# A change to a kernel

A Trainium2 kernel in Tile. Each change is traced through the code before it is run; then its result is given, and at the end why.

## The inputs

From the reference program:

~~~python
D_MODEL = 1024
BATCH = 1
SEQ = 1024
DEPTH = 1
CHUNK = 64
N_BRANCH = 3
BRANCH_WIDTH = D_MODEL // 2
POOL_WINDOWS = (2, 4, 8, 16)
N_POOL_GROUPS = len(POOL_WINDOWS)
POOL_GROUP = BRANCH_WIDTH // N_POOL_GROUPS
CONV_K = 3
SB_HEAD_DIM = 64
SB_HEADS = BRANCH_WIDTH // SB_HEAD_DIM
Q_BLOCK = 128
RMS_EPS = 1e-6
IN_SIZES = (BRANCH_WIDTH,) * 10 + (N_BRANCH * D_MODEL,)
N_IN = sum(IN_SIZES)
kernel_name = "hybrid_pool_conv_stickbreak_block"
_drawn_inputs = setup_inputs
def setup_inputs(seed: int = 0) -> dict:
    key = jax.random.key(seed)
    ks = jax.random.split(key, 10)
    f32 = jnp.float32
    x = jax.random.normal(ks[0], (BATCH, SEQ, D_MODEL), f32)
    pre_norm_g = 1.0 + 0.05 * jax.random.normal(ks[1], (DEPTH, D_MODEL), f32)
    w_in = jax.random.normal(ks[2], (DEPTH, D_MODEL, N_IN), f32) * D_MODEL ** -0.5
    pool_w = jax.random.normal(ks[3], (DEPTH, N_POOL_GROUPS, POOL_GROUP, POOL_GROUP), f32) * POOL_GROUP ** -0.5
    pool_scale = 1.0 + 0.1 * jax.random.normal(ks[4], (DEPTH, BRANCH_WIDTH), f32)
    conv_w = jax.random.normal(ks[5], (DEPTH, CONV_K, BRANCH_WIDTH), f32) * CONV_K ** -0.5
    conv_b = 0.01 * jax.random.normal(ks[6], (DEPTH, BRANCH_WIDTH), f32)
    w_branch = jax.random.normal(ks[7], (DEPTH, N_BRANCH, BRANCH_WIDTH, D_MODEL), f32) * BRANCH_WIDTH ** -0.5
    w_out = jax.random.normal(ks[8], (DEPTH, D_MODEL, D_MODEL), f32) * D_MODEL ** -0.5
    post_norm_g = 1.0 + 0.05 * jax.random.normal(ks[9], (DEPTH, D_MODEL), f32)
    return {"x": x, "pre_norm_g": pre_norm_g, "w_in": w_in, "pool_w": pool_w,
            "pool_scale": pool_scale, "conv_w": conv_w, "conv_b": conv_b,
            "w_branch": w_branch, "w_out": w_out, "post_norm_g": post_norm_g}
def setup_inputs(seed=0):
    import zlib
    import numpy as np
    out = dict(_drawn_inputs(seed))
    spreads = {}
    factors = {'conv_b': 8.0}
    for name, (base, spread) in spreads.items():
        noise = np.random.default_rng([zlib.crc32(name.encode()), seed]).standard_normal(out[name].shape)
        drawn = base * np.exp(spread * noise) if base else spread * noise
        out[name] = __import__('jax').numpy.asarray(drawn.astype(out[name].dtype))
    for name, factor in factors.items():
        out[name] = (out[name] * factor).astype(out[name].dtype)
    return out
~~~

## The kernel

This version passes the check below.

~~~python
from contextlib import ExitStack
import concourse.bass as bass
import concourse.tile as tile
from concourse import mybir
from concourse.masks import make_identity
from concourse._compat import with_exitstack
F32 = mybir.dt.float32
F32R = mybir.dt.float32r
AF = mybir.ActivationFunctionType
ALU = mybir.AluOpType
PSUM = bass.MemoryType.PSUM
P = 128
D = 1024
S = 1024
KB = D // P
HALF = 512
BW = 512
NB = BW // P
EPS = 1e-6
MASKED = -2.0 ** 60
WINDOWS = (2, 4, 8, 16)
PAD = 16
(POOL_V, POOL_G, CONV_X, CONV_GB, CONV_GC, CONV_G, SB_Q, SB_K, SB_V, SB_G, MERGE) = (4 * i for i in range(11))
HALVES = (slice(0, HALF), slice(HALF, S))
TOP, BOT = slice(0, 64), slice(64, P)
def f32(ap):
    return ap.bitcast(F32)
@with_exitstack
def hybrid_block_kernel(ctx, tc, x, g_pre, w_in, pool_w, pool_scale, conv_w, conv_b, w_branch, w_out, g_post, out):
    nc = tc.nc
    op = lambda name, bufs, **kw: ctx.enter_context(tc.tile_pool(name=name, bufs=bufs, **kw))
    const = op("const", 1)
    ps_g = op("ps_g", 3, space=PSUM)
    wraw = op("wraw", 3)
    wsp = op("wsp", 3)
    bigp = op("big", KB)
    def h_tiles(name):
        return [[bigp.tile([P, 4, HALF], F32R, tag="big", name=f"{name}{kh}_{t}") for t in range(2)] for kh in range(2)]
    hh, hl = h_tiles("hh"), h_tiles("hl")
    def block_halves(blocks):
        return [w_in[b, kh] for b in blocks for kh in range(2)]
    order = []
    for blocks in ([SB_K, SB_V], [SB_V + 1, SB_K + 1, SB_Q + 1], [SB_V + 2, SB_K + 2, SB_Q + 2],
                   [SB_G, SB_V + 3, SB_K + 3, SB_Q + 3], [SB_G + 1, SB_G + 2, SB_G + 3]):
        order += block_halves(blocks)
    ready = []
    def split(raw, hi, lo, eng):
        nc.scalar.copy(hi, raw)
        eng.tensor_tensor(out=lo, in0=raw, in1=f32(hi), op=ALU.subtract)
    def weight(raw, eng):
        hi = wsp.tile([P, HALF], F32R, tag="hi", name="w_hi")
        lo = wsp.tile([P, HALF], F32R, tag="lo", name="w_lo")
        split(raw, hi, lo, eng)
        return hi, lo
    def loaded(src, eng):
        raw = wraw.tile([P, HALF], F32, tag="raw", name="w_raw")
        nc.sync.dma_start(raw, src)
        return weight(raw, eng)
    def stationary():
        for n, src in enumerate(order):
            yield loaded(src, nc.vector if n < 4 else nc.gpsimd)
        first = plan[0][1]
        for kh in range(2):
            yield loaded(w_in[first[0], kh], nc.gpsimd)
        for d in range(KB):
            yield loaded(w_branch[2 * KB + d], nc.vector)
        for what, n in plan:
            if what == "branch":
                yield loaded(w_branch[n], nc.gpsimd)
            else:
                yield from pair_parts(n, n is first)
    source = stationary()
    def next_w(ahead=2):
        while len(ready) < 1 + ahead:
            got = next(source, None)
            if got is None:
                break
            ready.append(got)
        return ready.pop(0)
    plan = [("pair", (POOL_G + g, POOL_V + g)) for g in range(NB)]
    for c in range(NB):
        plan += [("pair", (CONV_X + c, CONV_GC + c)), ("pair", (CONV_GB + c, CONV_G + c))]
    for b in (2, 0, 1):
        for d in range(0, KB, 2):
            plan.append(("pair", (MERGE + b * KB + d, MERGE + b * KB + d + 1)))
            if b == 0 or b == 1 and d < 4:
                plan += [("branch", b * KB + d), ("branch", b * KB + d + 1)]
    plan += [("branch", KB + d) for d in range(4, KB)]
    held = {}
    def pair_parts(pair, first):
        a = {}
        for key, n, kh in (("11", pair[0], 0), ("21", pair[1], 0), ("22", pair[1], 1), ("12", pair[0], 1)):
            a[key] = held["raw"].tile([P, HALF], F32, tag="raw", name="s_raw")
            nc.sync.dma_start(a[key], w_in[n, kh])
        def total(a, b, how):
            o = held["sum"].tile([P, HALF], F32, tag="s", name="s")
            nc.vector.tensor_tensor(out=o, in0=a, in1=b, op=how)
            return o
        if not first:
            yield weight(a["11"], nc.gpsimd)
        s1 = total(a["21"], a["22"], ALU.add)
        s2 = total(s1, a["11"], ALU.subtract)
        yield weight(s2, nc.vector if first else nc.gpsimd)
        if not first:
            yield weight(a["12"], nc.gpsimd)
        yield weight(total(a["11"], a["21"], ALU.subtract), nc.gpsimd)
        yield weight(s1, nc.gpsimd)
        yield weight(a["22"], nc.gpsimd)
        yield weight(total(a["12"], s2, ALU.subtract), nc.gpsimd)
    expo = const.tile([P, 4], F32, name="expo")
    nc.gpsimd.memset(expo, -0.5)
    warm = const.tile([P, 1], F32, name="warm")
    nc.scalar.activation(warm, expo[:, 0:1], AF.Sigmoid)
    ident = const.tile([P, P], F32, name="ident")
    make_identity(nc, ident)
    ones = const.tile([P, 1], F32, name="ones")
    nc.gpsimd.memset(ones, 1.0)
    zeros = const.tile([P, 1], mybir.dt.bfloat16, name="zeros")
    ident_r = const.tile([P, P], F32R, name="ident_r")
    mask_r = const.tile([P, P], F32R, name="mask_r")
    pscale_sb = const.tile([P, NB], F32, name="pscale_sb")
    convw_sb = const.tile([P, NB, 3], F32, name="convw_sb")
    convb_sb = const.tile([P, NB], F32, name="convb_sb")
    rcnt = const.tile([P, 4, PAD], F32, name="rcnt")
    cnt = const.tile([P, PAD], F32, name="cnt")
    def load_small():
        nc.vector.memset(zeros, 0.0)
        nc.scalar.copy(ident_r, ident)
        future = wraw.tile([P, HALF], F32, tag="raw", name="future")[:, 0:P]
        nc.vector.memset(future, 0.0)
        nc.gpsimd.affine_select(out=future, in_=future, pattern=[[-1, P]], compare_op=ALU.is_gt, fill=MASKED, base=0,
                                channel_multiplier=1)
        nc.scalar.copy(mask_r, future)
        nc.sync.dma_start(pscale_sb, pool_scale)
        nc.sync.dma_start(convw_sb, conv_w)
        nc.sync.dma_start(convb_sb, conv_b)
        for t in range(PAD):
            nc.gpsimd.memset(cnt[:, t:t + 1], float(t + 1))
        for gi, w in enumerate(WINDOWS):
            nc.vector.tensor_scalar(out=rcnt[:, gi, :], in0=cnt, scalar1=float(w), scalar2=None, op0=ALU.min)
            nc.vector.reciprocal(out=rcnt[:, gi, :], in_=rcnt[:, gi, :])
    def half_block(ps, ws, t):
        n = 0
        for k in range(KB):
            hi, lo = ws[k // 4]
            a = slice(k % 4 * P, (k % 4 + 1) * P)
            for l, r in ((hi, hh), (hi, hl), (lo, hh)):
                nc.tensor.matmul(ps, l[:, a], r[k // 4][t][:, k % 4, :], start=(n == 0), stop=(n == 3 * KB - 1))
                n += 1
            yield k
    def block(post):
        ws = [next_w(), next_w()]
        for t in range(2):
            ps = ps_g.tile([P, HALF], F32, tag="g", name="g_ps")
            for k in half_block(ps, ws, t):
                if k == KB - 1:
                    post(t, ps)
                yield
    def run(gen):
        for _ in gen:
            pass
    def evict(o, ps, t):
        if t == 0:
            nc.scalar.copy(o, ps)
        else:
            nc.vector.tensor_copy(o, ps)
    def copy_into(o):
        return lambda t, ps: evict(o[:, HALVES[t]], ps, t)
    y_sb = []
    ysb_stack = ExitStack()
    ysb_pool = ysb_stack.enter_context(tc.tile_pool(name="ysb", bufs=4))
    qk_stack = ExitStack()
    qkp = qk_stack.enter_context(tc.tile_pool(name="qk", bufs=3))
    def tmp_tile():
        return qkp.tile([P, S], F32, tag="tmp", name="tmp", bufs=2)
    ops = {}
    def part(tag, name, **kw):
        return qkp.tile([P, S], F32R, tag=tag, name=name, **kw)
    def sub(o, a, b):
        nc.vector.tensor_tensor(out=o, in0=a, in1=f32(b), op=ALU.subtract)
    def k_parts(p):
        def post(t, ps):
            ts = HALVES[t]
            if t == 0:
                ops["k", p] = [(part("k", "khi"), part("kl", "klo", bufs=3)) for _ in range(2)]
            for side, other, (hi, lo) in zip((TOP, BOT), (BOT, TOP), ops["k", p]):
                nc.scalar.copy(hi[side, ts], ps[side, :])
                sub(lo[side, ts], ps[side, :], hi[side, ts])
                nc.scalar.copy(hi[other, ts], ps[side, :])
                nc.scalar.copy(lo[other, ts], f32(lo[side, ts]))
        return post
    def q_parts(p):
        def post(t, ps):
            ts = HALVES[t]
            if t == 0:
                ops["q", p] = [part("q", "qa"), part("q", "qb")]
            for side, other, q in zip((TOP, BOT), (BOT, TOP), ops["q", p]):
                nc.scalar.copy(q[side, ts], ps[side, :])
                sub(q[other, ts], ps[side, :], q[side, ts])
        return post
    with tc.tile_pool(name="xp", bufs=1) as xp, tc.tile_pool(name="ps_s", bufs=2, space=PSUM) as ps_s:
        g_bc = xp.tile([P, D], F32, tag="g", name="g_bc")
        nc.scalar.dma_start(g_bc, g_pre.broadcast_to([P, D]))
        xns = []
        def normed(i):
            xt = xp.tile([P, D], F32, tag="xt", name="xt", bufs=8)
            nc.sync.dma_start(xt, x[i * P:(i + 1) * P, :])
            junk = xp.tile([P, D], F32, tag="junk", name="junk")
            ssq = xp.tile([P, 1], F32, tag="ssq", name="ssq", bufs=4)
            nc.scalar.activation(junk, xt, AF.Square, accum_out=ssq)
            var = xp.tile([P, 1], F32, tag="var", name="var", bufs=4)
            nc.vector.tensor_scalar(out=var, in0=ssq, scalar1=1.0 / D, scalar2=EPS, op0=ALU.mult, op1=ALU.add)
            r = xp.tile([P, 1], F32, tag="rstd", name="rstd", bufs=4)
            nc.gpsimd.tensor_tensor(out=r, in0=var, in1=expo[:, 0:1], op=ALU.pow)
            nc.vector.scalar_tensor_tensor(out=xt, in0=xt, scalar=r, in1=g_bc, op0=ALU.mult, op1=ALU.mult)
            xns.append(xt)
        def transposed(i):
            ts = slice(i % 4 * P, (i % 4 + 1) * P)
            for kh in range(2):
                tp = ps_s.tile([P, 4, P], F32, tag="xtp", name="xtp", bufs=4)
                for j in range(4):
                    k = 4 * kh + j
                    nc.tensor.transpose(tp[:, j, :], xns[i][:, k * P:(k + 1) * P], ident)
                hi, lo = hh[kh][i // 4][:, :, ts], hl[kh][i // 4][:, :, ts]
                nc.scalar.copy(hi, tp)
                nc.vector.tensor_tensor(out=lo, in0=tp, in1=f32(hi), op=ALU.subtract)
        for i in range(4):
            normed(i)
        first_w = [next_w(0), next_w(0)]
        for i in range(4):
            transposed(i)
        for i in range(4, 8):
            normed(i)
        q_w = qkp.tile([P, 2, S], F32R, tag="vc", name="q_w", bufs=1)
        second_w = []
        for kh, ks in enumerate(HALVES):
            raw = wraw.tile([P, HALF], F32, tag="raw", name="w_raw")
            nc.sync.dma_start(raw, w_in[SB_Q, kh])
            split(raw, q_w[:, 0, ks], q_w[:, 1, ks], nc.gpsimd)
            second_w.append((q_w[:, 0, ks], q_w[:, 1, ks]))
        blocks = list(zip((first_w, second_w), (k_parts(0), q_parts(0))))
        for t in range(2):
            for ws, post in blocks:
                ps = ps_g.tile([P, HALF], F32, tag="g", name="g_ps")
                run(half_block(ps, ws, t))
                if t == 0 and post is blocks[0][1]:
                    for i in range(4, 8):
                        transposed(i)
                post(t, ps)
    load_small()
    def silu_block(s):
        def post(t, ps):
            nc.scalar.activation(s[:, HALVES[t]], ps, AF.Sigmoid)
            nc.vector.tensor_tensor(out=s[:, HALVES[t]], in0=ps, in1=s[:, HALVES[t]], op=ALU.mult)
        return block(post)
    with tc.tile_pool(name="au", bufs=3) as au, \
            tc.tile_pool(name="wt", bufs=3) as wtp, tc.tile_pool(name="ps_z", bufs=2, space=PSUM) as ps_z, \
            tc.tile_pool(name="ps_w", bufs=2, space=PSUM) as ps_w, \
            tc.tile_pool(name="ps_o", bufs=1, space=PSUM) as ps_o:
        def k_block(p):
            yield from block(k_parts(p))
        def q_block(p):
            yield from block(q_parts(p))
        def v_block(p):
            t = tmp_tile()
            yield from block(copy_into(t))
            ops["vt", p] = t
            if p == 0:
                v_split(0)
        def v_split(p):
            t = ops["vt", p]
            vc = qkp.tile([P, KB, 2, P], F32R, tag="vc", name="vc", bufs=1)
            for b in range(2):
                tp = ps_w.tile([P, 4, 2, 64], F32, tag="tp", name="tp")
                for j in range(4):
                    tok = (4 * b + j) * P
                    nc.tensor.transpose(tp[:, j].rearrange("p a b -> p (a b)"), t[:, tok:tok + P], ident)
                js = slice(4 * b, 4 * b + 4)
                for s in range(2):
                    h_at, l_at = (TOP, BOT) if s == 0 else (BOT, TOP)
                    nc.scalar.copy(vc[:, js, s, h_at], tp[:, :, s, :])
                    sub(vc[:, js, s, l_at], tp[:, :, s, :], vc[:, js, s, h_at])
            ops["v", p] = vc
        def g_block(p):
            s = tmp_tile()
            yield from silu_block(s)
            ops["g", p] = s
            if p < 3:
                nc.gpsimd.tensor_tensor(out=y_sb[p], in0=y_sb[p], in1=s, op=ALU.mult)
        def fillers(p):
            gens = ([v_block(0), v_block(1), k_block(1), q_block(1)], [v_block(2), k_block(2), q_block(2)],
                    [g_block(0), v_block(3), k_block(3), q_block(3)], [g_block(1), g_block(2), g_block(3)])[p]
            for g in gens:
                yield from g
        def logits(p, s, i):
            n = (i + 1) * P
            q = ops["q", p][s]
            k, kl = ops["k", p][s]
            qs = slice(i * P, n)
            sp = au.tile([P, S], F32, tag="sp", name="sp", bufs=4)
            sn = au.tile([P, S], F32, tag="sn", name="sn", bufs=2)
            mid = (i + 1) // 2 * P if n > HALF else 0
            for c0, c1 in ((mid, n), (0, mid)):
                if c0 == c1:
                    continue
                w = c1 - c0
                z = ps_z.tile([P, HALF], F32, tag="z", name="z")
                nc.tensor.matmul(z[:, :w], q[:, qs], k[:, c0:c1], start=True, stop=False)
                if c1 == n:
                    nc.tensor.matmul(z[:, w - P:w], ident_r, mask_r, start=False, stop=False)
                nc.tensor.matmul(z[:, :w], q[:, qs], kl[:, c0:c1], start=False, stop=True)
                nc.scalar.activation(sn[:, c0:c1], z[:, :w], AF.Sigmoid, scale=-0.125)
                nc.scalar.activation(sp[:, c0:c1], z[:, :w], AF.Sigmoid, scale=0.125)
            rev = sn[:, 0:n][:, ::-1]
            nc.vector.tensor_tensor_scan(out=rev, data0=rev, data1=zeros.to_broadcast([P, n]), initial=1.0, op0=ALU.mult,
                                         op1=ALU.max)
            nc.gpsimd.tensor_tensor(out=sp[:, 0:n - 1], in0=sp[:, 0:n - 1], in1=sn[:, 1:n], op=ALU.mult)
            ops["w", p, s, i] = sp
        def transposes(p, s, i):
            sp = ops.pop(("w", p, s, i))
            key = ("wt", p, s, i // 2)
            wh, wl = ops.setdefault(key, ([], []))
            qsub = slice((i % 2) * P, (i % 2) * P + P)
            for c, j0 in enumerate(range(0, i + 1, 4)):
                j1 = min(i + 1, j0 + 4)
                m = j1 - j0
                if c >= len(wh):
                    wh.append(wtp.tile([P, 4, 2 * P], F32R, tag="wh", name="wh"))
                    wl.append(wtp.tile([P, 4, 2 * P], F32R, tag="wl", name="wl"))
                tp = ps_w.tile([P, 4, P], F32, tag="tp", name="tp")
                for j in range(j0, j1):
                    nc.tensor.transpose(tp[:, j - j0, :], sp[:, j * P:(j + 1) * P], ident)
                nc.scalar.copy(wh[c][:, 0:m, qsub], tp[:, 0:m, :])
                sub(wl[c][:, 0:m, qsub], tp[:, 0:m, :], wh[c][:, 0:m, qsub])
        def values(p, s, i):
            wh, wl = ops.pop(("wt", p, s, i // 2))
            vc = ops["v", p]
            rows, other = (BOT, TOP) if s else (TOP, BOT)
            if len(y_sb) <= p:
                y_sb.append(ysb_pool.tile([P, S], F32, tag="ysb", name="ysb"))
            o = ps_o.tile([P, 2 * P], F32, tag="o", name="o")
            for j in range(i + 1):
                cs = slice(0, 2 * P) if j < i else slice(P, 2 * P)
                for wt in (wl, wh):
                    nc.tensor.matmul(o[:, cs], vc[:, j, s, :], wt[j // 4][:, j % 4, cs],
                                     start=(j == 0 and wt is wl), stop=(j == i and wt is wh))
            low = au.tile([P, 2 * P], F32, tag="low", name="low", bufs=2)
            nc.scalar.copy(low[rows, :], o[other, :])
            nc.vector.tensor_tensor(out=y_sb[p][rows, (i - 1) * P:(i + 1) * P], in0=o[rows, :], in1=low[rows, :], op=ALU.add)
        steps = [(p, s, i) for p in range(4) for s in range(2) for i in range(KB)]
        LAG = 3
        AHEAD = 6
        fill = None
        for n in range(len(steps) + LAG + 1):
            if n < len(steps):
                p, s, i = steps[n]
                at = 8 * s + i
                if at == 0:
                    if fill is not None:
                        run(fill)
                    fill = fillers(p)
                    total = (64, 48, 64, 48)[p]
                    used = AHEAD
                    for _ in range(AHEAD):
                        next(fill, None)
                logits(p, s, i)
            else:
                at = 15
            if p == 3:
                done = total * (8 * s + i + 1 + max(0, n - len(steps) + 1)) // (16 + LAG)
            else:
                done = total * (at + 1) // 16
            quota = max(0, done - used)
            used += quota
            for _ in range(quota // 2):
                next(fill, None)
            if 0 <= n - LAG < len(steps):
                transposes(*steps[n - LAG])
            for _ in range(quota - quota // 2):
                next(fill, None)
            m = n - LAG - 1
            if m >= 0 and steps[m][2] % 2 == 1:
                values(*steps[m])
                if steps[m][1:] == (1, KB - 1) and steps[m][0] < 3:
                    v_split(steps[m][0] + 1)
        run(fill)
        for ts in HALVES:
            nc.vector.tensor_tensor(out=y_sb[3][:, ts], in0=y_sb[3][:, ts], in1=ops["g", 3][:, ts], op=ALU.mult)
    qk_stack.close()
    def pool_of(name, bufs, **kw):
        stack = ExitStack()
        return stack.enter_context(tc.tile_pool(name=name, bufs=bufs, reuse_waits="tile", **kw)), stack.close
    dram = op("dram", 1, space=bass.MemoryType.DRAM)
    def kept(name, n):
        return [dram.tile([P, S], F32, tag=f"{name}{i}", name=f"{name}{i}") for i in range(n)]
    proj_d, gp_d, gc_d, yp_d, yc_d = kept("proj", KB), kept("gp", KB), kept("gc", KB), kept("yp", NB), kept("yc", NB)
    def split_y(y, pool):
        hi = pool.tile([P, S], F32R, tag="yhi", name="yhi")
        lo = pool.tile([P, S], F32R, tag="ylo", name="ylo")
        split(y, hi, lo, nc.vector)
        return hi, lo
    def branch_proj(ys, weights, post, banks):
        whi, wlo = weights
        for t in range(2):
            pp = banks.tile([P, HALF], F32, tag="pp", name="pp")
            n = 0
            for k in range(NB):
                a = slice(k * P, (k + 1) * P)
                yh, yl = ys[k]
                for l, r in ((wlo, yh), (whi, yl), (whi, yh)):
                    nc.tensor.matmul(pp, l[:, a], r[:, HALVES[t]], start=(n == 0), stop=(n == 3 * NB - 1))
                    n += 1
            post(HALVES[t], pp)
    ps_p = op("ps_p", 3, space=PSUM)
    tpool, close_t = pool_of("quarters", 6, side="right")
    (b11, b12), (b21, b22) = [[(hh[kh][t], hl[kh][t]) for t in range(2)] for kh in range(2)]
    def quarter(name):
        return tuple(tpool.tile([P, 4, HALF], F32R, tag="t", name=f"{name}{x}") for x in "hl")
    t1, t2, t3 = quarter("t1"), quarter("t2"), quarter("t3")
    t4 = b12
    stp, close_stp = pool_of("stp", 2, side="right")
    ysp, close_ysp = pool_of("ysp", 4, side="right")
    def build_quarters(j):
        def temp():
            return stp.tile([P, HALF], F32, tag="q", name="q", bufs=6)
        def whole(b):
            o = temp()
            nc.vector.tensor_tensor(out=o, in0=f32(b[0][:, j, :]), in1=f32(b[1][:, j, :]), op=ALU.add)
            return o
        def minus(a, b, q):
            o = temp()
            nc.vector.tensor_tensor(out=o, in0=a, in1=b, op=ALU.subtract)
            split(o, q[0][:, j, :], q[1][:, j, :], nc.vector)
            return o
        f12, f22 = whole(b12), whole(b22)
        d1 = minus(f12, whole(b11), t1)
        d2 = minus(f22, d1, t2)
        minus(f22, f12, t3)
        minus(whole(b21), d2, t4)
    def product(b):
        hi, lo = next_w()
        at_g = turn[0] % 5 < 3
        bank = ps_g.tile([P, HALF], F32, tag="g", name="g_ps") if at_g else held["q"].tile([P, HALF], F32, tag="q", name="q_ps")
        turn[0] += 1
        n = 0
        for j in range(4):
            a = slice(j * P, (j + 1) * P)
            for l, r in ((hi, b[0]), (hi, b[1]), (lo, b[0])):
                nc.tensor.matmul(bank, l[:, a], r[:, j, :], start=(n == 0), stop=(n == 11))
                n += 1
        return bank
    turn = [0]
    early = []
    early += [product(b11), product(b21)]
    y_parts = [split_y(y, ysp) for y in y_sb]
    ysb_stack.close()
    held["raw"] = op("sraw", 5, reuse_waits="tile")
    held["sum"] = op("ssum", 3, reuse_waits="tile")
    for d in range(KB):
        o = stp.tile([P, S], F32, tag="o", name="proj")
        branch_proj(y_parts, next_w(), lambda ts, pp: nc.scalar.copy(o[:, ts], pp), ps_p)
        nc.sync.dma_start(proj_d[d], o)
        if d % 2 == 0:
            build_quarters(d // 2)
    close_ysp()
    close_stp()
    tmps, close_tmps = pool_of("tmps", 1, side="right")
    held["q"] = op("ps_q", 2, space=PSUM, reuse_waits="tile")
    def run_pair(fin0, fin1, mid=None):
        m1, u2, u3 = [tmps.tile([P, HALF], F32, tag=t, name=t) for t in ("m1", "u2", "u3")]
        p1, p2 = early or (product(b11), None)
        nc.scalar.copy(m1, p1)
        if p2 is not None:
            fin0(0, p2, m1)
            early.clear()
        added(u2, product(t2), m1)
        if p2 is None:
            fin0(0, product(b21), m1)
        added(u3, product(t3), u2)
        m5 = product(t1)
        added(u2, m5, u2)
        fin1(1, m5, u3)
        fin1(0, product(t4), u3)
        if mid is not None:
            mid()
        fin0(1, product(b22), u2)
    def added(o, ps, add):
        nc.vector.tensor_tensor(out=o, in0=ps, in1=add, op=ALU.add)
    def copy_fin(o):
        return lambda t, ps, add: added(o[:, HALVES[t]], ps, add)
    def gate_fin(g):
        def fin(t, ps, add):
            o = g[:, HALVES[t]]
            added(o, ps, add)
            nc.scalar.activation(o, o, AF.Sigmoid)
        return fin
    def summed(ps, add):
        u = gpool.tile([P, HALF], F32, tag="pr", name="u", bufs=2)
        added(u, ps, add)
        return u
    def silu_fin(s):
        def fin(t, ps, add):
            u = summed(ps, add)
            nc.scalar.activation(s[:, HALVES[t]], u, AF.Sigmoid)
            nc.vector.tensor_tensor(out=s[:, HALVES[t]], in0=u, in1=s[:, HALVES[t]], op=ALU.mult)
        return fin
    def times_fin(o):
        def fin(t, ps, add):
            u = summed(ps, add)
            nc.vector.tensor_tensor(out=o[:, HALVES[t]], in0=u, in1=o[:, HALVES[t]], op=ALU.mult)
        return fin
    def padded(pool, tag, bufs=1):
        return pool.tile([P, PAD + S], F32, tag=tag, name=tag, bufs=bufs)
    def conv_branch(pool, mid):
        for c in range(NB):
            xc = padded(pool, "pb2")[:, PAD:]
            z = padded(pool, "pb0")
            nc.vector.memset(z[:, 0:PAD], 0.0)
            run_pair(copy_fin(xc), copy_fin(z[:, PAD:]), mid if c == 0 else None)
            nc.vector.tensor_tensor(out=z[:, PAD:], in0=z[:, PAD:], in1=xc, op=ALU.mult)
            acc = padded(pool, "pb1")[:, PAD:]
            nc.vector.tensor_scalar(out=acc, in0=z[:, PAD - 2:PAD - 2 + S], scalar1=convw_sb[:, c, 0:1],
                                    scalar2=convb_sb[:, c:c + 1], op0=ALU.mult, op1=ALU.add)
            for j in (1, 2):
                nc.vector.scalar_tensor_tensor(out=acc, in0=z[:, PAD - 2 + j:PAD - 2 + j + S], scalar=convw_sb[:, c, j:j + 1],
                                               in1=acc, op0=ALU.mult, op1=ALU.add)
            s = gpool.tile([P, S], F32, tag="g", name="sig")
            run_pair(times_fin(acc), silu_fin(s))
            nc.vector.tensor_tensor(out=s, in0=acc, in1=s, op=ALU.mult)
            nc.sync.dma_start(yc_d[c], s)
    def pool_branch(pool):
        raw = wraw.tile([P, HALF], F32, tag="raw", name="pw")
        pw_hi = pool.tile([P, HALF], F32R, tag="pwh", name="pwh", bufs=1)
        pw_lo = pool.tile([P, HALF], F32R, tag="pwl", name="pwl", bufs=1)
        nc.sync.dma_start(raw, pool_w)
        split(raw, pw_hi, pw_lo, nc.vector)
        def mix(gi, s, ph, pl):
            a = slice(gi * P, (gi + 1) * P)
            for t in range(2):
                mx = ps_p.tile([P, HALF], F32, tag="pp", name="mx")
                for n, (l, r) in enumerate(((pw_lo, ph), (pw_hi, pl), (pw_hi, ph))):
                    nc.tensor.matmul(mx, l[:, a], r[:, HALVES[t]], start=(n == 0), stop=(n == 2))
                nc.vector.scalar_tensor_tensor(out=s[:, HALVES[t]], in0=mx, scalar=pscale_sb[:, gi:gi + 1],
                                               in1=s[:, HALVES[t]], op0=ALU.mult, op1=ALU.mult)
            nc.sync.dma_start(yp_d[gi], s)
        last = None
        for gi, w in enumerate(WINDOWS):
            v, nxt, spare = padded(pool, "v", 2), padded(pool, "pb1"), padded(pool, "pb2")
            cur = v
            for b_ in (v, nxt, spare):
                nc.vector.memset(b_[:, 0:PAD], 0.0)
            s = gpool.tile([P, S], F32, tag="g", name="sig")
            run_pair(silu_fin(s), copy_fin(v[:, PAD:]), last)
            sh = 1
            while sh < w:
                nc.vector.tensor_tensor(out=nxt[:, PAD:], in0=cur[:, PAD:], in1=cur[:, PAD - sh:PAD + S - sh], op=ALU.add)
                cur, nxt, spare = nxt, spare, nxt
                sh *= 2
            hd = pool.tile([P, PAD], F32, tag="phd", name="phd", bufs=1)
            nc.vector.tensor_tensor(out=hd, in0=cur[:, PAD:2 * PAD], in1=rcnt[:, gi, :], op=ALU.mult)
            nc.vector.scalar_tensor_tensor(out=nxt[:, PAD:], in0=cur[:, PAD:], scalar=1.0 / w, in1=v[:, PAD:],
                                           op0=ALU.mult, op1=ALU.subtract)
            nc.vector.tensor_tensor(out=nxt[:, PAD:2 * PAD], in0=hd, in1=v[:, PAD:2 * PAD], op=ALU.subtract)
            ph = gpool.tile([P, S], F32R, tag="g", name="ph")
            pl = gpool.tile([P, S], F32R, tag="g", name="pl")
            split(nxt[:, PAD:], ph, pl, nc.vector)
            last = lambda gi=gi, s=s, ph=ph, pl=pl: mix(gi, s, ph, pl)
        return last
    gpool = op("gates", 4, reuse_waits="tile")
    def gate_pair():
        gs = [gpool.tile([P, S], F32, tag="g", name="g") for _ in range(2)]
        run_pair(gate_fin(gs[0]), gate_fin(gs[1]))
        return gs
    def part_of(src, ts):
        o = gpool.tile([P, HALF], F32, tag="pr", name="pr", bufs=2)
        nc.sync.dma_start(o, src[:, ts])
        return o
    def parts_in_dram(d):
        return [part_of(proj_d[d], ts) for ts in HALVES]
    work, close_work = pool_of("work", 2)
    conv_branch(work, pool_branch(work))
    close_work()
    for d in range(0, KB, 2):
        prs = parts_in_dram(d)
        for i, g in enumerate(gate_pair()):
            for ts, pr in zip(HALVES, prs if i == 0 else parts_in_dram(d + 1)):
                nc.vector.tensor_tensor(out=g[:, ts], in0=g[:, ts], in1=pr, op=ALU.mult)
            nc.sync.dma_start(proj_d[d + i], g)
    ypp, close_ypp = pool_of("ypp", 4)
    def y_parts_of(srcs):
        parts = []
        for src in srcs:
            hi = ypp.tile([P, S], F32R, tag="yhi", name="yhi")
            lo = ypp.tile([P, S], F32R, tag="ylo", name="ylo")
            for ts in HALVES:
                split(part_of(src, ts), hi[:, ts], lo[:, ts], nc.vector)
            parts.append((hi, lo))
        return parts
    def merged(ys, d, g, prs, take):
        def post(ts, pp):
            nc.vector.tensor_tensor(out=g[:, ts], in0=pp, in1=g[:, ts], op=ALU.mult)
            nc.gpsimd.tensor_tensor(out=g[:, ts], in0=prs[0 if ts is HALVES[0] else 1], in1=g[:, ts], op=ALU.add)
            if take is not None:
                take(d, ts, g[:, ts])
        branch_proj(ys, next_w(), post, ps_p)
        if take is None:
            nc.sync.dma_start(proj_d[d], g)
    def gated(ys, pairs=KB // 2):
        for d in range(0, 2 * pairs, 2):
            prs = parts_in_dram(d)
            for i, g in enumerate(gate_pair()):
                merged(ys, d + i, g, prs if i == 0 else parts_in_dram(d + 1), None)
    m_parts = {}
    def take_merged(d, ts, m):
        if d not in m_parts:
            o = (held["m"].tile([P, 2, S], F32R, tag="m", name="m", bufs=4) if d < 4
                 else bigp.tile([P, 2, S], F32R, tag="big", name="m"))
            m_parts[d] = (o[:, 0, :], o[:, 1, :])
        split(m, m_parts[d][0][:, ts], m_parts[d][1][:, ts], nc.vector)
    def out_weight(o, d, es):
        raw = wraw.tile([P, HALF], F32, tag="raw", name="wo_raw")
        nc.sync.dma_start(raw, w_out[d, :, es])
        split(raw, o[:, 0, :], o[:, 1, :], nc.gpsimd)
        return o[:, 0, :], o[:, 1, :]
    wo = ([], [])
    def taken_back():
        for d in range(KB):
            if d < 4:
                m = held["m"].tile([P, S], F32, tag="mr", name="mr", bufs=2)
                nc.sync.dma_start(m, proj_d[d])
                take_merged(d, slice(0, S), m)
            if d % 2 == 0:
                o = bigp.tile([P, 4, HALF], F32R, tag="big", name="oh")
            wo[0].append(out_weight(o[:, d % 2 * 2:d % 2 * 2 + 2, :], d, HALVES[0]))
            yield d
    coming_back = taken_back()
    waiting = []
    def take(*merged_half):
        waiting.append(merged_half)
        if len(waiting) > 1:
            take_merged(*waiting.pop(0))
        next(coming_back, None)
    gated(y_parts_of(yp_d))
    y_conv = y_parts_of(yc_d)
    gated(y_conv, 2)
    gs = gate_pair() + gate_pair()
    close_tmps()
    close_t()
    held["m"] = op("fin", 1, side="right", reuse_waits="tile")
    next(coming_back)
    for d in range(4, KB):
        merged(y_conv, d, gs[d - 4], parts_in_dram(d), take)
    take_merged(*waiting.pop(0))
    for _ in coming_back:
        pass
    close_ypp()
    wo1p = op("wo1", KB, reuse_waits="tile")
    fin = held["m"]
    gpost_sb = fin.tile([P, D], F32, tag="gpost", name="gpost_sb")
    nc.sync.dma_start(gpost_sb, g_post.broadcast_to([P, D]))
    for d in range(KB):
        wo[1].append(out_weight(wo1p.tile([P, 2, HALF], F32R, tag="wo", name="wo"), d, HALVES[1]))
    def out_products(i, ps, ds, h, es):
        a = slice(i * P, (i + 1) * P)
        for d in ds:
            (mh, ml), (oh, ol) = m_parts[d], wo[h][d]
            for n, (l, r) in enumerate(((ml, oh), (mh, ol), (mh, oh))):
                nc.tensor.matmul(ps, l[:, a], r[:, es], start=(d == 0 and n == 0), stop=(d == KB - 1 and n == 2))
    turn = [0]
    def out_bank():
        turn[0] += 1
        return (ps_g.tile([P, HALF], F32, tag="g", name="o_ps") if turn[0] % 2
                else ps_p.tile([P, HALF], F32, tag="pp", name="o_ps"))
    def square(ps, var):
        junk = fin.tile([P, HALF], F32, tag="junk", name="junk")
        ssq = fin.tile([P, 1], F32, tag="ssq", name="ssq", bufs=4)
        nc.scalar.activation(junk[:, 0:ps.shape[-1]], ps, AF.Square, accum_out=ssq)
        o = fin.tile([P, 1], F32, tag="var", name="var", bufs=S // P + 4)
        if var is None:
            nc.vector.tensor_scalar(out=o, in0=ssq, scalar1=1.0 / D, scalar2=EPS, op0=ALU.mult, op1=ALU.add)
        else:
            nc.vector.scalar_tensor_tensor(out=o, in0=ssq, scalar=1.0 / D, in1=var, op0=ALU.mult, op1=ALU.add)
        return o
    def scaled(ps, o, es):
        nc.vector.tensor_tensor(out=o, in0=ps, in1=gpost_sb[:, es], op=ALU.mult)
    kept_o, kept_var = [], []
    def first_half(i, ps):
        kept_var.append(square(ps, None))
        o = (held["raw"].tile([P, HALF], F32, tag="raw", name="o0") if i < 5
             else held["sum"].tile([P, HALF], F32, tag="s", name="o0"))
        scaled(ps, o, HALVES[0])
        kept_o.append(o)
    n_tok = S // P
    ahead = [ps_g.tile([P, HALF], F32, tag="g", name="o_ps") for _ in range(3)]
    for ds in (range(KB - 1), range(KB - 1, KB)):
        for i in range(3):
            out_products(i, ahead[i], ds, 0, slice(0, HALF))
    for i in range(n_tok):
        if i < 3:
            ps = ahead[i]
        else:
            ps = out_bank()
            out_products(i, ps, range(KB), 0, slice(0, HALF))
        first_half(i, ps)
    for i in range(n_tok):
        a = slice(i * P, (i + 1) * P)
        xr = gpool.tile([P, D], F32, tag="g", name="xr")
        nc.sync.dma_start(xr, x[a, :])
        o1 = gpool.tile([P, HALF], F32, tag="pr", name="o1", bufs=2)
        var = kept_var[i]
        pieces = (slice(0, HALF),) if i < n_tok - 1 else (slice(0, 256), slice(256, HALF))
        for es in pieces:
            ps = out_bank()[:, 0:es.stop - es.start]
            out_products(i, ps, range(KB), 1, es)
            var = square(ps, var)
            scaled(ps, o1[:, es], slice(HALF + es.start, HALF + es.stop))
        r = fin.tile([P, 1], F32, tag="rstd", name="rstd", bufs=2)
        nc.gpsimd.tensor_tensor(out=r, in0=var, in1=expo[:, 0:1], op=ALU.pow)
        for o, es in [(kept_o[i], HALVES[0])] + [(o1[:, es], slice(HALF + es.start, HALF + es.stop)) for es in pieces]:
            nc.vector.scalar_tensor_tensor(out=o, in0=o, scalar=r, in1=xr[:, es], op0=ALU.mult, op1=ALU.add)
            nc.sync.dma_start(out[a, es], o)
_INS = ["x", "pre_norm_g", "w_in", "pool_w", "pool_scale", "conv_w", "conv_b", "w_branch", "w_out", "post_norm_g"]
_OUTS = [((S, D), "float32")]
def kernel(**inputs):
    import numpy as _np
    import concourse.bacc as _bacc
    import concourse.tile as _tile
    from concourse import mybir as _mybir
    from concourse.bass_utils import run_bass_kernel_spmd as _run
    x = _np.asarray(inputs["x"]).reshape(S, D)
    v = {"x": x}
    v.update((name, _np.asarray(inputs[name])) for name in _INS[1:])
    rows = lambda a, n: a.reshape(n, P).T
    v["pre_norm_g"] = v["pre_norm_g"].reshape(1, D)
    nb = v["w_in"].shape[-1] // P
    v["w_in"] = v["w_in"].reshape(2, 4, P, nb, P).transpose(3, 0, 2, 1, 4).reshape(nb, 2, P, HALF)
    v["pool_w"] = v["pool_w"].reshape(NB, P, P).transpose(1, 0, 2).reshape(P, HALF)
    v["pool_scale"] = rows(v["pool_scale"], NB)
    v["conv_w"] = v["conv_w"].reshape(3, NB, P).transpose(2, 1, 0)
    v["conv_b"] = rows(v["conv_b"], NB)
    v["w_branch"] = v["w_branch"].reshape(3, NB, P, KB, P).transpose(0, 3, 2, 1, 4).reshape(3 * KB, P, HALF)
    v["w_out"] = v["w_out"].reshape(KB, P, D)
    v["post_norm_g"] = v["post_norm_g"].reshape(1, D)
    nc = _bacc.Bacc("TRN2", target_bir_lowering=False, num_devices=1)
    arrays, args = {}, []
    for name in v:
        a = _np.ascontiguousarray(v[name])
        arrays[f"in_{name}_dram"] = a
        args.append(nc.dram_tensor(f"in_{name}_dram", a.shape, _mybir.dt.from_np(a.dtype), kind="ExternalInput").ap())
    for i, (shape, dtype) in enumerate(_OUTS):
        dt = _mybir.dt.from_np(_np.dtype(dtype))
        args.append(nc.dram_tensor(f"out_{i}_dram", shape, dt, kind="ExternalOutput").ap())
    with _tile.TileContext(nc) as tc:
        hybrid_block_kernel(tc, *args)
    r = _run(nc, [arrays], core_ids=[0])
    return _np.asarray(r.results[0]["out_0_dram"]).reshape(1, S, D)
~~~

## The check

Each version is built for the chip and then run in the instruction-level simulator with its race detector on. The run must end, and the outputs must be finite and agree with the reference within bounds. A version can fail by a data race, a semaphore race, a deadlock, NaN or inf, wrong values, a read of memory that it has not written, or a refusal by the build. The simulator fills memory that was never written with NaN and refuses most reads of bytes that still belong to an earlier tile. Tile gives a tile its slot at its first write; tiles of one tag take their slots in the order in which the code first writes them, while other ready work may be reordered; a deadlock over slots is found when the kernel is built.

## Change 1, to the kernel above

~~~diff
--- before.py
+++ after.py
@@ -58,7 +58,7 @@
         return weight(raw, eng)
     def stationary():
         for n, src in enumerate(order):
-            yield loaded(src, nc.vector if n < 4 else nc.gpsimd)
+            yield loaded(src, nc.vector if 2 <= n < 4 else nc.gpsimd)
         first = plan[0][1]
         for kh in range(2):
             yield loaded(w_in[first[0], kh], nc.gpsimd)
@@ -139,13 +139,13 @@
         for gi, w in enumerate(WINDOWS):
             nc.vector.tensor_scalar(out=rcnt[:, gi, :], in0=cnt, scalar1=float(w), scalar2=None, op0=ALU.min)
             nc.vector.reciprocal(out=rcnt[:, gi, :], in_=rcnt[:, gi, :])
-    def half_block(ps, ws, t):
+    def half_block(ps, ws, t, cols=slice(0, HALF)):
         n = 0
         for k in range(KB):
             hi, lo = ws[k // 4]
             a = slice(k % 4 * P, (k % 4 + 1) * P)
             for l, r in ((hi, hh), (hi, hl), (lo, hh)):
-                nc.tensor.matmul(ps, l[:, a], r[k // 4][t][:, k % 4, :], start=(n == 0), stop=(n == 3 * KB - 1))
+                nc.tensor.matmul(ps[:, cols], l[:, a], r[k // 4][t][:, k % 4, cols], start=(n == 0), stop=(n == 3 * KB - 1))
                 n += 1
             yield k
     def block(post):
@@ -200,11 +200,12 @@
         return post
     with tc.tile_pool(name="xp", bufs=1) as xp, tc.tile_pool(name="ps_s", bufs=2, space=PSUM) as ps_s:
         g_bc = xp.tile([P, D], F32, tag="g", name="g_bc")
-        nc.scalar.dma_start(g_bc, g_pre.broadcast_to([P, D]))
         xns = []
         def normed(i):
             xt = xp.tile([P, D], F32, tag="xt", name="xt", bufs=8)
             nc.sync.dma_start(xt, x[i * P:(i + 1) * P, :])
+            if i == 1:
+                nc.sync.dma_start(g_bc, g_pre.broadcast_to([P, D]))
             junk = xp.tile([P, D], F32, tag="junk", name="junk")
             ssq = xp.tile([P, 1], F32, tag="ssq", name="ssq", bufs=4)
             nc.scalar.activation(junk, xt, AF.Square, accum_out=ssq)
@@ -224,29 +225,38 @@
                 hi, lo = hh[kh][i // 4][:, :, ts], hl[kh][i // 4][:, :, ts]
                 nc.scalar.copy(hi, tp)
                 nc.vector.tensor_tensor(out=lo, in0=tp, in1=f32(hi), op=ALU.subtract)
-        for i in range(4):
-            normed(i)
+        def q_weights():
+            for kh, ks in enumerate(HALVES):
+                raw = wraw.tile([P, HALF], F32, tag="raw", name="w_raw")
+                nc.sync.dma_start(raw, w_in[SB_Q, kh])
+                split(raw, q_w[:, 0, ks], q_w[:, 1, ks], nc.gpsimd)
+                yield q_w[:, 0, ks], q_w[:, 1, ks]
+        normed(0)
+        normed(1)
         first_w = [next_w(0), next_w(0)]
-        for i in range(4):
-            transposed(i)
+        transposed(0)
+        normed(2)
+        q_w = qkp.tile([P, 2, S], F32R, tag="vc", name="q_w", bufs=1)
+        second_w = list(q_weights())
+        transposed(1)
+        normed(3)
+        k_post, q_post = k_parts(0), q_parts(0)
+        k_ps, q_ps = [ps_g.tile([P, HALF], F32, tag="g", name="g_ps") for _ in range(2)]
+        run(half_block(k_ps, first_w, 0, slice(0, 256)))
+        transposed(2)
+        run(half_block(q_ps, second_w, 0, slice(0, 256)))
+        transposed(3)
         for i in range(4, 8):
             normed(i)
-        q_w = qkp.tile([P, 2, S], F32R, tag="vc", name="q_w", bufs=1)
-        second_w = []
-        for kh, ks in enumerate(HALVES):
-            raw = wraw.tile([P, HALF], F32, tag="raw", name="w_raw")
-            nc.sync.dma_start(raw, w_in[SB_Q, kh])
-            split(raw, q_w[:, 0, ks], q_w[:, 1, ks], nc.gpsimd)
-            second_w.append((q_w[:, 0, ks], q_w[:, 1, ks]))
-        blocks = list(zip((first_w, second_w), (k_parts(0), q_parts(0))))
-        for t in range(2):
-            for ws, post in blocks:
-                ps = ps_g.tile([P, HALF], F32, tag="g", name="g_ps")
-                run(half_block(ps, ws, t))
-                if t == 0 and post is blocks[0][1]:
-                    for i in range(4, 8):
-                        transposed(i)
-                post(t, ps)
+        for i, (ps, ws, post) in enumerate(((k_ps, first_w, k_post), (q_ps, second_w, q_post))):
+            for n in half_block(ps, ws, 0, slice(256, HALF)):
+                if i == 1 and n % 2 == 1:
+                    transposed(4 + n // 2)
+            post(0, ps)
+        for ws, post in ((first_w, k_post), (second_w, q_post)):
+            ps = ps_g.tile([P, HALF], F32, tag="g", name="g_ps")
+            run(half_block(ps, ws, 1))
+            post(1, ps)
     load_small()
     def silu_block(s):
         def post(t, ps):
~~~

### Trace

1. The diff, hunk by hunk.
- `stationary`: the first two `loaded` calls move the `lo` subtraction from `nc.vector` to `nc.gpsimd`. Tags `raw`, `hi`, `lo`.
- `half_block`: new argument `cols`; it slices the PSUM output and the moving operand.
- `g_bc`: the load leaves `nc.scalar` and its place before `normed`. It becomes a `nc.sync` load inside `normed`, under `if i == 1:`, after the load of `xt`.
- Prologue: `q_weights` generator; `normed`, `transposed`, weights and matmuls interleaved; `k_ps` and `q_ps` in tag `g` filled in two column halves, 0:256 and 256:512.
- Second token half: `transposed(4..7)` move into the q block; the two t=1 blocks follow in order.

2. The engine move. The instruction is `eng.tensor_tensor(out=lo, in0=raw, in1=f32(hi), op=ALU.subtract)`. Its operands `raw`, `hi` and `lo` are SBUF tiles. The Trainium skill bars GpSimd from PSUM, and no PSUM operand is present. `hi` is written by `nc.scalar.copy(hi, raw)` just before, and Tile makes the wait. The move is legal.

3. `half_block` with `cols`. Shapes for `slice(0, 256)`: `ps[:, 0:256]`, `l[:, a]` is 128 x 128, `r[k // 4][t][:, k % 4, 0:256]` is 128 x 256. They match. The default slice 0:512 keeps `block` as it was.
Question: does the second column half spoil the first, since its n = 0 matmul has `start=True` in the same 2 KiB bank? The PSUM page says that a first matmul clears the written bits of the whole bank, not the data. The group on columns 0:256 has finished its 24 matmuls (8 k times 3) before that start, and TensorE matmuls run in program order. Nothing accumulates onto 0:256 again, so 0:256 keeps its sum. `post(0, ps)` then reads 0:512 with both halves written.

4. Which `hh`/`hl` columns exist at each matmul. `transposed(i)` writes `ts = slice(i % 4 * P, ...)` for both kh.
- `transposed(0)` and `transposed(1)` write 0:256 of t = 0; both precede `run(half_block(k_ps, first_w, 0, slice(0, 256)))`.
- `transposed(2)` and `transposed(3)` write 256:512; both precede the loop with `slice(256, HALF)`.
- In that loop at i = 1, k comes out as 0..7; odd values 1, 3, 5, 7 give `transposed(4)`, `(5)`, `(6)`, `(7)`. All four occur before the t = 1 blocks.
Each `transposed(i)` needs `xns[i]`: `normed(2)` and `normed(3)` precede 2 and 3, and `normed` 4..7 run before the loop. The indices close. The transposes inside the q group write `xtp` tiles, which are other banks than `q_ps`.

5. Slots. Tag `g` of `ps_g` has 3 banks: `k_ps`, `q_ps`, then the t = 1 k tile. The t = 1 q tile waits for `k_ps`, whose last readers are in `post(0, ps)` at i = 0, earlier in code. First writes come in the order k, q, k, q. `ps_s` holds `xtp` with 4 banks; 3 + 4 = 7 of 8. `wraw` has 3 raws: two for `first_w`, then two for q, each freed by its split. `first_w` holds two of the three `hi`/`lo` slots. No cycle appears.

6. New names. `q_weights` refers to `q_w`, which is assigned on the line before `second_w = list(q_weights())`; the generator runs only there. `k_post` and `q_post` create `ops["k", 0]` and `ops["q", 0]` at t == 0, and t = 1 is posted later. Both sides agree.

7. The `g_bc` load. Question: does every reader of `g_bc` come after the load? The tile is made by `g_bc = xp.tile([P, D], F32, tag="g", name="g_bc")`, which writes nothing. The only write now is `if i == 1: nc.sync.dma_start(g_bc, g_pre.broadcast_to([P, D]))`.
The reader is in the body of every `normed(i)`: `nc.vector.scalar_tensor_tensor(out=xt, in0=xt, scalar=r, in1=g_bc, op0=ALU.mult, op1=ALU.mult)`.
Run by hand:
- `normed(0)`: loads x[0:128], skips the load of `g_bc` because i = 0, squares, makes `var` and `r`, then multiplies by `g_bc`. No write to `g_bc` has been traced.
- `normed(1)`: loads x[128:256], then loads `g_bc`, then multiplies by it.
The calls are `normed(0)` followed by `normed(1)`, so the first read is one call ahead of the only write.

8. Can scheduling rescue it? Dependencies are taken from the traced order: the read in `normed(0)` comes first, so the later DMA is at most a write after a read, and has to wait for that read. No edge makes the read wait for the load. A tile also gets its slot at its first write, so at this read `g_bc` has no written bytes and not even a slot of its own. No earlier write of the same tile exists: `const`, `xp` and the other tags are separate tiles. The 128 x 1024 operand of token block 0 is therefore memory never written.

9. Consequence if it ran on. NaN-filled bytes would turn `xt` for tokens 0..127 into NaN and spread through `hh` and `hl`. That is downstream of the unwritten read itself. `normed(1..7)` are properly ordered after the load, so the fault is confined to block 0 but certain.

10. Weighing. Steps 2 to 6 close: the split bank keeps its finished sum, the transposes precede their matmuls, and the slots rotate. Step 7 does not close, and holds on every schedule, because program order itself has the read before the write. It comes among the first Vector instructions of the kernel. The forecast is a refusal of a read of `g_bc` before it is written, in `normed(0)`; NaN or a build refusal are the less likely names for the same fault.

Verdict before the run: it reads memory that it has not written, or goes out of bounds (chance of passing: 3 in 100).

### Result

The version read memory that it had not written, or went out of bounds.

~~~text
RuntimeError: Attempt to read data for sbuf tensor g_bc_109 (id: 26) accessed memory that's uninitialized
~~~

## Trying a fix

Step 7 found this fault: the unwritten SBUF tensor in the message, `g_bc_109` (id 26), is the tile `g_bc`, read in `normed(0)`. The guard `if i == 1:` set it off. The only load must precede the first multiply; guarding on 0 still leaves it behind a load of `xt`.

~~~diff
--- before.py
+++ after.py
@@ -205,5 +205,5 @@
             xt = xp.tile([P, D], F32, tag="xt", name="xt", bufs=8)
             nc.sync.dma_start(xt, x[i * P:(i + 1) * P, :])
-            if i == 1:
+            if i == 0:
                 nc.sync.dma_start(g_bc, g_pre.broadcast_to([P, D]))
             junk = xp.tile([P, D], F32, tag="junk", name="junk")
~~~

With `i == 0`, the whole of `g_bc` is loaded once, before all eight multiplies, so each has a write to wait for. No tile, slot or PSUM bank is added. The remaining risk is a fault hidden behind the first, in the split banks or the interleaved prologue; the finished 0:256 sums survive the second start, and the three `g` slots rotate without a cycle. A pass is expected. Chance of passing: 92 in 100.

The patched version passed the check.

The run confirms that a load traced at `i == 0` gives every multiply by `g_bc` its producer; the patched version was not run on a chip. The patch cures the fault and adds no order beyond that need. It gives up the place of the `g_bc` load behind the load of x[128:256]; the interleaving stays. No other printed place shows the slip. The split banks and interleaved prologue passed together, not each alone.

## Why change 1 failed

Tile takes its dependencies from program order, so a read traced before the tile's only write has no producer to wait for. Before the change, `nc.scalar.dma_start(g_bc, g_pre.broadcast_to([P, D]))` stood ahead of every `normed` call. A chip would be harmed too (not run): with the read ordered first, tokens 0 to 127 are scaled by leftover bytes instead of `pre_norm_g`.

The trace in hindsight. The forecast was right, by the right cause. Step 7 decided it by running the first two calls by hand, and step 8 showed that no edge could reverse the order. The recounts hold: 24 matmuls per column group, 3 + 4 = 7 PSUM banks, `transposed(4)` to `transposed(7)` at the odd values 1, 3, 5 and 7. The result settles step 10's doubt over the name of the fault: the build finished, and the simulator refused the read. The failing run does not test whether the split bank keeps its finished sum or the transposes precede their matmuls, but the patched version keeps the engine move, the split-bank matmuls and the interleaved transposes, and it passed.

To carry over. When a one-time load shared by all calls moves inside a per-block helper under a condition on the index, run the first call by hand: every read of the loaded tile must come after the load in the order of the code.
